# Two-layer trunk with four gated mixing branches and residual output projection

A Trainium2 kernel in Tile, and a series of changes to it. Each change is traced through the code, then its result is given.

The kernel streams weights from HBM through four `raw` buffers, splits each half-block into F32R high and low parts, and forms every projection from three TensorE matmuls per step in two `psg` tiles. Branch work (HGRN, selected attention, memory attention, retention) is written as generators that `stream.pump` advances after each half-block, at most one step per task and two productive steps per full pump, with up to four block-moving DMAs per tick. Intermediate tiles share the 18 slots of tag `g`, and branch matmuls use two `PB` tiles metered by `stream.bank` and `stream.free`. Each branch ends as a split pair that the gate stage multiplies with `wbr`, after which `wout` adds to the residual `xs`. Tile orders readers and writers, and a tag's tiles are first written in code order.

## The inputs

The reference program's inputs, by name, type and shape:

~~~text
x: float32 [1, 256, 2048]
mem: float32 [1, 256, 2048]
norm_g: float32 [2, 2048]
w_in: float32 [2, 2048, 15944]
qk_norm_g: float32 [2, 4, 128]
ret_norm_g: float32 [2, 4, 128]
hgrn_norm_g: float32 [2, 4, 128]
lb_logits: float32 [2, 4, 128]
w_mem_kv: float32 [2, 2048, 1024]
w_branch: float32 [2, 4, 512, 2048]
w_out: float32 [2, 2048, 2048]
~~~

## The kernel

This version passes the check below.

~~~python
from collections import deque
from contextlib import ExitStack
import numpy as np
import concourse.bass as bass
import concourse.tile as tile
from concourse import mybir
from concourse._compat import with_exitstack
F32 = mybir.dt.float32
F32R = mybir.dt.float32r
U8 = mybir.dt.uint8
AF = mybir.ActivationFunctionType
OP = mybir.AluOpType
AX = mybir.AxisListType
DM, S, L, W, NH, HD, CH = 2048, 256, 2, 512, 4, 128, 64
NIH, NID, TOPK = 8, 64, 64
EPS = 1e-6
ISQ = HD ** -0.5
NEG, TAKEN, BETWEEN = -3.0e38, -3.3e38, -3.1e38
O_AQ, O_AK, O_AV, O_AZ, O_QI, O_KI = 0, 512, 1024, 1536, 2048, 2560
O_BQ, O_BK, O_BV, O_BZ = 2632, 3144, 3656, 4168
O_CF, O_CI, O_CQ, O_CZ = 4680, 5192, 5704, 6216
O_MQ, O_MZ, O_G = 6728, 7240, 7752
INW = O_G + 4 * DM
BR_ORDER = (2, 0, 3, 1)
CHUNKS = (
    [(O_CF, 512), (O_CQ, 512), (O_CI, 512), (O_CZ, 512)]
    + [(O_QI, 256), (O_QI + 256, 328), (O_AQ, 512), (O_AK, 512), (O_AV, 512), (O_AZ, 512)]
    + [(O_MQ, 512), (O_MZ, 512), (O_BQ, 512), (O_BK, 512), (O_BV, 512), (O_BZ, 512)]
    + [(O_G + n * DM + d * 512, 512) for d in range(4) for n in BR_ORDER]
)
CHUNK_AT, _o = {}, 0
for _c, _n in CHUNKS:
    CHUNK_AT[_c] = _o
    _o += DM * _n
assert _o == DM * INW
C_ID, C_D, C_COS, C_SIN, C_LEV = 0, 32, 32 + 1536, 32 + 1536 + 256, 32 + 1536 + 512
QUADS, FROM = (2, 8), (0, 1, 2, 0, 1, 0)
C_END = C_LEV + 16 + 48 * len(QUADS)
def shape_constants():
    c = np.zeros((128, C_END), np.float32)
    s = np.arange(128) % 32
    c[:, C_ID:C_ID + 32] = s[:, None] == np.arange(32)[None, :]
    log_g = np.log1p(-np.exp2(-5.0 - np.arange(NH)))
    t = np.arange(S)
    dist = np.abs(t[None, :] - t[:, None])
    seen = (t[:, None] // CH) <= (t[None, :] // CH)
    dec = np.where(seen[:, None, :], np.exp(log_g[None, :, None] * dist[:, None, :]), 0.0) * ISQ
    c[:, C_D:C_D + 1024] = dec[:128].reshape(128, 1024)
    c[:, C_D + 1024:C_D + 1536] = dec[128:, :, 128:].reshape(128, 512)
    inv = np.float32(10000.0) ** (-np.arange(0, HD, 2, dtype=np.float32) / np.float32(HD))
    ang = t.astype(np.float32)[:, None] * inv[None, :]
    cos, sin = np.cos(ang), np.sin(ang)
    for i in range(2):
        r = slice(128 * i, 128 * i + 128)
        c[:, C_COS + 128 * i:C_COS + 128 * i + 128] = np.concatenate([cos[r], cos[r]], 1)
        c[:, C_SIN + 128 * i:C_SIN + 128 * i + 128] = np.concatenate([-sin[r], sin[r]], 1)
    c[:, C_LEV:C_LEV + 16] = s[:, None] == 2 * np.arange(16)[None, :]
    for i, m in enumerate(QUADS):
        at, block = np.divmod(np.arange(48), 6 * m)
        start = 4 * m * at + m * np.array(FROM)[block // m]
        c[:, C_LEV + 16 + 48 * i:C_LEV + 64 + 48 * i] = (s[:, None] >= start) & (s[:, None] < start + m)
    return c
class Task:
    def __init__(self, steps):
        self.steps, self.done, self.value = steps, False, None
    def step(self):
        try:
            return next(self.steps) is not BLOCKED
        except StopIteration as e:
            self.done, self.value = True, e.value
            return True
BLOCKED = object()
MEM_ORDER = (
    ((0, 0), (1, 0), (0, 1), (1, 1), (0, 2), (0, 3), (1, 2), (1, 3)),
    ((0, 0), (0, 1), (0, 2), (0, 3), (1, 0), (1, 1), (1, 2), (1, 3)),
)
PAIR_ORDER = ((0, 0), (0, 1), (0, 2), (1, 0), (1, 1), (1, 2), (0, 3), (1, 3))
GEN, HL, RAW = 18, 4, 4
MOVES, STEPS, BANKS, WARM = 4, 2, 2, 9
class Stream:
    def __init__(self):
        self.loaded = self.cut = self.used = self.ticks = self.idle = self.banks = 0
        self.owed = self.due = self.sent = 0
        self.raw, self.parts, self.tasks, self.moves = deque(), deque(), [], deque()
    def add(self, steps):
        t = Task(steps)
        self.tasks.append(t)
        return t
    def rest(self, n):
        until = self.ticks + n
        while self.ticks < until:
            yield BLOCKED
    def bank(self):
        while self.banks == BANKS:
            yield BLOCKED
        self.banks += 1
    def free(self):
        self.banks -= 1
    def tick(self, part=1.0):
        self.ticks += part
        self.owed = min(self.owed + MOVES * part, MOVES)
        while self.owed >= 1 and self.moves:
            self.owed -= 1
            self.sent += 1
            self.moves.popleft()(self.sent)
    def pump(self, part):
        self.tick(part)
        self.due = min(self.due + STEPS * part, STEPS)
        for t in list(self.tasks):
            if self.due < 1:
                break
            self.due -= t.step()
            if t.done:
                self.tasks.remove(t)
    def finish(self, t):
        while not t.done:
            moved = t.step()
            if t.done:
                self.tasks.remove(t)
            elif not moved:
                ahead = self.tasks[:self.tasks.index(t)]
                if not any(u.step() for u in ahead):
                    self.tick()
                    self.idle += 1
                    assert self.idle < 1000
                self.tasks = [u for u in self.tasks if not u.done]
        return t.value
def gemm_plan(wmem, win, wbr, wout):
    p = []
    def add(src, off, n, nb=4):
        p.extend((src, off + b * 512 * n, n) for b in range(nb))
    for l in range(L):
        p.extend((wmem, (2 * l + i) * DM * 512 + b * 512 * 512, 512) for i, b in MEM_ORDER[l])
    def pair(*at):
        p.extend((src, off + b * 512 * 512, 512) for (src, off), b in ((at[i], b) for i, b in PAIR_ORDER))
    for l in range(L):
        pair(*((win, l * DM * INW + CHUNK_AT[c]) for c in (O_CF, O_CQ)))
        for c, n in CHUNKS[2:16]:
            add(win, l * DM * INW + CHUNK_AT[c], n)
        for d in range(4):
            for n in BR_ORDER:
                add(win, l * DM * INW + CHUNK_AT[O_G + n * DM + d * 512], 512)
                add(wbr, ((l * 4 + n) * 4 + d) * W * 512, 512, 1)
        pair(*((wout, (l * 4 + c) * DM * 512) for c in range(2)))
        for c in range(2, 4):
            add(wout, (l * 4 + c) * DM * 512, 512)
    return p
def wait_for(box, key):
    while key not in box:
        yield BLOCKED
    return box[key]
@with_exitstack
def trunk(ctx: ExitStack, tc: tile.TileContext, x, xt, memt, ng, qkg, hg, lbl, win, wmem, wbr, wout,
          cf, out):
    nc = tc.nc
    te, ve, ac, po, sy = nc.tensor, nc.vector, nc.scalar, nc.gpsimd, nc.sync
    cst = ctx.enter_context(tc.tile_pool(name="cst", bufs=1))
    wpool = ctx.enter_context(tc.tile_pool(name="wpool", bufs=HL))
    gen = ctx.enter_context(tc.tile_pool(name="gen", bufs=GEN))
    xtp = ctx.enter_context(tc.tile_pool(name="xtp", bufs=8))
    sml = ctx.enter_context(tc.tile_pool(name="sml", bufs=24))
    psg = ctx.enter_context(tc.tile_pool(name="psg", bufs=2, space=bass.MemoryType.PSUM))
    psb = ctx.enter_context(tc.tile_pool(name="psb", bufs=2, space=bass.MemoryType.PSUM))
    def G(shape, name, dt=F32):
        return gen.tile(shape, dt, tag="g", name=name)
    def SM(n, name):
        return sml.tile([128, n], F32, tag="s", name=name)
    def PB(name):
        return psb.tile([128, 1024], F32, tag="pb", name=name)
    def dram(t, off, pitch, n):
        return bass.AP(tensor=t.tensor, offset=t.offset + off, ap=[[pitch, 128], [1, n]])
    xs = cst.tile([128, 2, DM], F32, name="xs")
    csb = cst.tile([128, C_END], F32, name="csb")
    msb = cst.tile([128, C_END - C_LEV], U8, name="msb")
    ones = cst.tile([128, 32], F32, name="ones")
    ngs = cst.tile([128, L, 16], F32, name="ngs")
    qks = cst.tile([128, L, 4], F32, name="qks")
    hgs = cst.tile([128, 2, W], F32, name="hgs")
    lbs = cst.tile([128, L, NH], F32, name="lbs")
    nhalf = cst.tile([128, 1], F32, name="nhalf")
    ident = csb[:, C_ID:C_ID + 32]
    ve.memset(nhalf, -0.5)
    ve.memset(ones, 1.0)
    plan = gemm_plan(wmem, win, wbr, wout)
    stream = Stream()
    def load(fine=False):
        src, off, n = plan[stream.loaded]
        raw = wpool.tile([128, 4, n], F32, tag="raw", name="raw", bufs=RAW)
        stream.loaded += 1
        stream.raw.append((raw, n))
        def part(a, b):
            sy.dma_start(raw[:, a:b, :].rearrange("p k n -> p (k n)"), dram(src, off + a * n, 4 * n, (b - a) * n))
        if fine:
            return part
        part(0, 4)
    def split_weights(fine=False, then=None):
        raw, n = stream.raw[0]
        j = stream.cut % 2
        hi = wpool.tile([128, 2, n], F32R, tag="hi", name="whi")
        lo = wpool.tile([128, 2, n], F32R, tag="lo", name="wlo")
        for a, b in [(0, 1), (1, 2)] if fine else [(0, 2)]:
            r = raw[:, 2 * j + a:2 * j + b, :]
            ac.copy(hi[:, a:b, :], r)
            ve.tensor_sub(lo[:, a:b, :], r, hi[:, a:b, :].bitcast(F32))
            if then and a == 0:
                then()
        stream.parts.append((hi, lo))
        stream.cut += 1
        if j:
            stream.raw.popleft()
            if stream.loaded < len(plan):
                load()
    def gemms(lhs, outs, n, names, tail=False, order=None, then=None):
        tiles = [psg.tile([128, 2, 512], F32, tag="pg", name=name) for name in names]
        nb = len(lhs)
        for o, b in order or [(o, b) for o in range(len(outs)) for b in range(nb)]:
            if isinstance(lhs[b], Task):
                lhs[b] = stream.finish(lhs[b])
            ah, al = lhs[b]
            ps, (src, off) = tiles[o], outs[o]
            assert plan[stream.used // 2] == (src, off + b * 512 * n, n)
            for j in range(2):
                wh, wl = stream.parts.popleft()
                steps = [(k, t) for k in range(2) for t in range(2)]
                if tail and b == nb - 1 and j:
                    steps.sort(key=lambda kt: kt[1])
                for k, t in steps:
                    c = slice(t * 128, t * 128 + 128)
                    first, last = b == 0 and j == 0 and k == 0, b == nb - 1 and j == 1 and k == 1
                    te.matmul(ps[:, t, :n], ah[:, 2 * j + k, c], wh[:, k, :], start=first, stop=False)
                    te.matmul(ps[:, t, :n], ah[:, 2 * j + k, c], wl[:, k, :], start=False, stop=False)
                    te.matmul(ps[:, t, :n], al[:, 2 * j + k, c], wh[:, k, :], start=False, stop=last)
                stream.used += 1
                stream.pump(n / 512)
                if stream.cut < 2 * len(plan):
                    split_weights()
            if then and b == nb - 1:
                then[o](ps)
        return tiles
    def gemm(lhs, src, off, n, name, tail=False):
        return gemms(lhs, [(src, off)], n, [name], tail)[0]
    def split(src, pool, tag, name):
        hi = pool.tile([128, 4, 256], F32R, tag=tag, name=name + "h")
        lo = pool.tile([128, 4, 256], F32R, tag=tag, name=name + "l")
        ac.copy(hi, src)
        ve.tensor_sub(lo, src, hi.bitcast(F32))
        return hi, lo
    def split_scaled(src, g, pool, tag, name):
        hi = pool.tile([128, 4, 256], F32R, tag=tag, name=name + "h")
        lo = pool.tile([128, 4, 256], F32R, tag=tag, name=name + "l")
        for k in range(4):
            ac.activation(hi[:, k, :], src[:, k, :], AF.Copy, scale=g[:, k:k + 1])
            ve.scalar_tensor_tensor(lo[:, k, :], src[:, k, :], g[:, k:k + 1], hi.bitcast(F32)[:, k, :],
                                    op0=OP.mult, op1=OP.subtract)
        return hi, lo
    def rsq(ss, n, scale, name):
        v = SM(n, name + "v")
        ve.tensor_scalar(v, ss, scale, EPS, op0=OP.mult, op1=OP.add)
        r = SM(n, name + "r")
        po.tensor_tensor(r, v, nhalf.to_broadcast([128, n]), op=OP.pow)
        return r
    def fold(cuts, nb, name):
        inner = G([128, nb, 128], name + "i")
        at = 0
        for shape, src in cuts:
            n = int(np.prod(shape))
            part = inner[:, at:at + n, :]
            if len(shape) == 2:
                part = part.rearrange("p (a b) c -> p a b c", a=shape[0])
            ve.transpose(part, src)
            at += n
        yield from stream.rest(1)
        whole = G([128, nb, 128], name)
        def move(q, a, b):
            q.dma_start(whole[b, :, a], inner[a, :, b])
        cut = [slice(32 * i, 32 * i + 32) for i in range(4)]
        left = [(a, b) for a in cut for b in cut]
        def moved(i):
            move((po, sy)[i % 2], *left.pop())
        stream.moves.extend([moved] * 16)
        while left:
            yield BLOCKED
        yield from stream.rest(3)
        return whole
    def transposed(src, name):
        u = yield from fold([((4, 2), src.rearrange("p t (h c) -> p h t c", h=4))], 8, name)
        return u.rearrange("p (h t) c -> p h (t c)", h=4)
    def evac(ps, rs, name, n=512):
        u = G([128, 2, n], name)
        for t in range(2):
            if rs is None:
                ac.copy(u[:, t, :], ps[:, t, :n])
            else:
                ac.activation(u[:, t, :], ps[:, t, :n], AF.Copy, scale=rs[:, t:t + 1])
        return u
    def bc(a, n):
        return a[:, :, None].to_broadcast([128, a.shape[1], n])
    def normed_t(ps, rs, g, name):
        u = evac(ps, rs, name + "u")
        def turn():
            sq = G([128, 2, 512], name + "sq")
            ac.activation(sq, u, AF.Square)
            yield
            ss = SM(8, name + "ss")
            ve.reduce_sum(ss, sq.rearrange("p t (h d) -> p (t h) d", h=4), axis=AX.X)
            r = rsq(ss, 8, 1.0 / HD, name)
            yield
            qn = u.rearrange("p t (h d) -> p (t h) d", h=4)
            ve.tensor_mul(qn, qn, bc(r, HD))
            yield
            pt = yield from transposed(u, name + "pt")
            ac.activation(pt, pt, AF.Copy, scale=g)
            return pt
        return turn()
    def gate_path(ps, rs, name):
        sg = G([128, 2, 512], name + "sg")
        zs = G([128, 2, 512], name + "zs")
        for t in range(2):
            ac.activation(sg[:, t, :], ps[:, t, :], AF.Sigmoid, scale=rs[:, t:t + 1])
            ve.scalar_tensor_tensor(zs[:, t, :], ps[:, t, :], rs[:, t:t + 1], sg[:, t, :],
                                    op0=OP.mult, op1=OP.mult)
        return zs
    def branch_t(y, name):
        u = yield from transposed(y, name + "pt")
        return split(u, gen, "g", name)
    def head_norm(ps, zs, g, name):
        v = ps.rearrange("p (a d) -> p a d", a=8)
        zg = G([128, 2, 512], name + "zg")
        ve.tensor_tensor(zg, zs, g[:, None, :].to_broadcast([128, 2, W]), op=OP.mult)
        sq = G([128, 8, 128], name + "sq")
        ac.activation(sq, v, AF.Square)
        yield
        ss = SM(8, name + "ss")
        ve.reduce_sum(ss, sq, axis=AX.X)
        r = rsq(ss, 8, 1.0 / HD, name)
        yield
        y1 = G([128, 8, 128], name + "y1")
        ve.tensor_mul(y1, v, bc(r, HD))
        stream.free()
        y = G([128, 2, 512], name + "y")
        ve.tensor_tensor(y, y1.rearrange("p (t h) d -> p t (h d)", t=2), zg, op=OP.mult)
        yield
        return (yield from branch_t(y, name))
    def attend(box, names, keys, name):
        qt = yield from wait_for(box, names[0])
        kt = yield from wait_for(box, names[1])
        masks = None
        if names[4] is not None:
            masks = yield from wait_for(box, names[4])
        y = G([128, 2, 512], name + "y")
        for t in range(2):
            nk = keys[t]
            nb = nk // 128
            yield from stream.bank()
            lg = PB(f"{name}lg{t}")[:, :4 * nk].rearrange("p (h s) -> p h s", h=4)
            for h in range(4):
                te.matmul(lg[:, h, :], qt[:, h, t * 128:t * 128 + 128], kt[:, h, :nk], start=True, stop=True)
            yield
            if masks is not None:
                lm = G([128, 4, nk], f"{name}lm{t}")
                ve.tensor_add(lm, lg, masks[t][:, None, :].to_broadcast([128, 4, nk]))
                lg = lm
                stream.free()
            mx = SM(4, f"{name}mx{t}")
            ve.reduce_max(mx, lg, axis=AX.X)
            nm = SM(4, f"{name}nm{t}")
            ve.tensor_scalar(nm, mx, -ISQ, None, op0=OP.mult)
            yield
            p = G([128, 4, nk], f"{name}p{t}")
            sm = SM(4, f"{name}sm{t}")
            for h in range(4):
                ac.activation(p[:, h, :], lg[:, h, :], AF.Exp, bias=nm[:, h:h + 1], scale=ISQ,
                              accum_out=sm[:, h:h + 1])
            if masks is None:
                stream.free()
            yield
            rc = SM(4, f"{name}rc{t}")
            ve.reciprocal(rc, sm)
            pt = yield from fold([((4 * nb,), p.rearrange("p h (b s) -> p (h b) s", b=nb))], 4 * nb, f"{name}pT{t}")
            pt = pt.rearrange("p (h b) s -> p h (b s)", h=4)
            v = yield from wait_for(box, names[2])
            yield
            yield from stream.bank()
            ov = PB(f"{name}ov{t}")[:, :512].rearrange("p (h d) -> p h d", h=4)
            for h in range(4):
                for b in range(nb):
                    te.matmul(ov[:, h, :], pt[:, h, b * 128:b * 128 + 128], v[:, b, h * 128:h * 128 + 128],
                              start=b == 0, stop=b == nb - 1)
            yield
            on = G([128, 4, 128], f"{name}on{t}")
            ve.tensor_mul(on, ov, bc(rc, HD))
            stream.free()
            zs = yield from wait_for(box, names[3])
            ve.tensor_tensor(y[:, t, :], on.rearrange("p h d -> p (h d)"), zs[:, t, :], op=OP.mult)
            yield
        yield
        return (yield from branch_t(y, name))
    def selection(qi0, qi1, name):
        wv = SM(16, name + "w").rearrange("p (t h) -> p t h", t=2)
        ve.tensor_scalar(wv, qi1[:, :, 320:328], NIH ** -0.5, None, op0=OP.mult)
        kk = G([128, 2, 2, 64], name + "kk")
        ac.copy(kk, qi1[:, :, None, 256:320].to_broadcast([128, 2, 2, 64]))
        yield
        kit = yield from fold([((2,), kk.rearrange("p t a d -> p t (a d)"))], 2, name + "kt")
        kit = kit.rearrange("p t s -> p (t s)")
        qit = yield from fold([((2, 2), u[:, :, :256].rearrange("p t (b c) -> p b t c", b=2)) for u in (qi0, qi1)],
                              8, name + "qt")
        qit = qit.rearrange("p (b t) s -> p b (t s)", b=4)
        masks = []
        for t in range(2):
            nk = 128 * (t + 1)
            per = 1024 // nk
            sc = G([128, nk], f"{name}sc{t}")
            for g in range(8 // per):
                yield
                yield from stream.bank()
                ps = PB(f"{name}rp{t}{g}").rearrange("p (h s) -> p h s", h=per)
                for h in range(g * per, g * per + per):
                    j = (h % 2) * (per // 2) + (h % per) // 2
                    q = slice((h % 2) * 64, (h % 2) * 64 + 64)
                    te.matmul(ps[:, j, :], qit[q, h // 2, t * 128:t * 128 + 128], kit[q, :nk],
                              start=True, stop=True)
                rl = G([128, per, nk], f"{name}rl{t}{g}")
                ac.activation(rl, ps, AF.Relu, scale=NID ** -0.5)
                stream.free()
                for h in range(g * per, g * per + per):
                    j = (h % 2) * (per // 2) + (h % per) // 2
                    if h == 0:
                        ve.tensor_scalar(sc, rl[:, j, :], wv[:, t, h:h + 1], None, op0=OP.mult)
                    else:
                        ve.scalar_tensor_tensor(sc, rl[:, j, :], wv[:, t, h:h + 1], sc, op0=OP.mult, op1=OP.add)
            ve.memset(sc[0:64, nk - 64:nk], NEG)
            m8 = [SM(8, f"{name}m8{t}{i}") for i in range(2)]
            for i in range(TOPK // 8):
                yield
                ve.max(m8[i % 2], sc)
                ve.match_replace(sc, m8[i % 2], sc, TAKEN)
            mk = G([128, nk], f"{name}mk{t}")
            ve.tensor_scalar(mk, sc, BETWEEN, -1.0e30, op0=OP.is_gt, op1=OP.mult)
            masks.append(mk)
        return masks
    def rope_t(ps, rs, name):
        a = G([128, 2, 512], name + "a")
        b = G([128, 2, 512], name + "b")
        for t in range(2):
            pv = ps[:, t, :].rearrange("p (h d) -> p h d", h=4)
            av = a[:, t, :].rearrange("p (h d) -> p h d", h=4)
            bv = b[:, t, :].rearrange("p (h d) -> p h d", h=4)
            ct = csb[:, C_COS + 128 * t:C_COS + 128 * t + 128][:, None, :].to_broadcast([128, 4, 128])
            st = csb[:, C_SIN + 128 * t:C_SIN + 128 * t + 128][:, None, :].to_broadcast([128, 4, 128])
            ve.scalar_tensor_tensor(av, pv, rs[:, t:t + 1], ct, op0=OP.mult, op1=OP.mult)
            for lo, hi in ((0, 64), (64, 0)):
                ve.scalar_tensor_tensor(bv[:, :, lo:lo + 64], pv[:, :, hi:hi + 64], rs[:, t:t + 1],
                                        st[:, :, lo:lo + 64], op0=OP.mult, op1=OP.mult)
        ve.tensor_tensor(a, a, b, op=OP.add)
        def turn():
            yield
            return (yield from transposed(a, name + "pt"))
        return turn()
    def mix_values(blocks, v, name):
        ps = PB(name + "o").rearrange("p (t h d) -> p t h d", t=2, h=4)
        a00, a01, a11 = blocks
        for h in range(4):
            d = slice(h * 128, h * 128 + 128)
            te.matmul(ps[:, 0, h, :], a00(h), v[:, 0, d], start=True, stop=True)
        for h in range(4):
            d = slice(h * 128, h * 128 + 128)
            te.matmul(ps[:, 1, h, :], a01(h), v[:, 0, d], start=True, stop=False)
            te.matmul(ps[:, 1, h, :], a11(h), v[:, 1, d], start=False, stop=True)
        return ps.rearrange("p t h d -> p (t h d)")
    def retention_scores(qt, kt, name):
        yield from stream.bank()
        p0 = PB(name + "s0").rearrange("p (h t) -> p h t", h=4)
        for h in range(4):
            te.matmul(p0[:, h, :], kt[:, h, 0:128], qt[:, h, :], start=True, stop=True)
        s0 = G([128, 4, 256], name + "s0s")
        ve.tensor_mul(s0, p0, csb[:, C_D:C_D + 1024].rearrange("p (h t) -> p h t", h=4))
        stream.free()
        yield
        yield from stream.bank()
        p1 = PB(name + "s1")[:, :512].rearrange("p (h t) -> p h t", h=4)
        for h in range(4):
            te.matmul(p1[:, h, :], kt[:, h, 128:256], qt[:, h, 128:256], start=True, stop=True)
        s1 = G([128, 4, 128], name + "s1s")
        ve.tensor_mul(s1, p1, csb[:, C_D + 1024:C_D + 1536].rearrange("p (h t) -> p h t", h=4))
        stream.free()
        return (lambda h: s0[:, h, 0:128]), (lambda h: s0[:, h, 128:256]), (lambda h: s1[:, h, :])
    def hgrn_scores(uf, uq, lb, olb, name):
        f = yield from transposed(uf, name + "f")
        ac.activation(f, f, AF.Sigmoid)
        for h in range(4):
            ve.tensor_scalar(f[:, h, :], f[:, h, :], olb[:, h:h + 1], lb[:, h:h + 1], op0=OP.mult, op1=OP.add)
        yield
        kd = G([128, 4, 256], name + "k")
        ve.tensor_scalar(kd, f, -1.0, 1.0, op0=OP.mult, op1=OP.add)
        q0 = yield from transposed(uq, name + "q0")
        qd = G([128, 4, 256], name + "q")
        ve.tensor_mul(qd, q0, f)
        yield
        kf, qf = (u.rearrange("p h t -> p (h t)") for u in (kd, qd))
        tot = f.rearrange("p h t -> p (h t)")
        def decayed(m, tot):
            nb = 512 // m
            tv = tot.rearrange("p (b two) -> p b two", two=2)
            qv = qf.rearrange("p (b two j) -> p b two j", two=2, j=m)
            kv = kf.rearrange("p (b two j) -> p b two j", two=2, j=m)
            ve.tensor_mul(qv[:, :, 1, :], qv[:, :, 1, :], tv[:, :, 0:1].to_broadcast([128, nb, m]))
            ve.tensor_mul(kv[:, :, 0, :], kv[:, :, 0, :], tv[:, :, 1:2].to_broadcast([128, nb, m]))
            if m == 64:
                return None
            nt = G([128, nb], f"{name}T{m}")
            ve.tensor_mul(nt, tv[:, :, 0], tv[:, :, 1])
            return nt
        strips = [slice(32 * i, 32 * i + 32) for i in range(4)]
        def eight(mask, *shape):
            return mask[:, None].to_broadcast([128, 8, *shape])
        own = G([128, 1024], name + "own")
        ve.tensor_mul(own, q0.rearrange("p h t -> p (h t)"), kf)
        yield
        near = G([128, 512], name + "near")
        ve.tensor_mul(near, qf.rearrange("p (b two) -> p b two", two=2)[:, :, 1],
                      kf.rearrange("p (b two) -> p b two", two=2)[:, :, 0])
        a = G([128, 8, 128], name + "A")
        po.memset(a, 0.0)
        yield from stream.rest(2)
        yield from stream.bank()
        ps = PB(name + "dg")
        for i, st in enumerate(strips):
            te.matmul(ps[st, 0:256].rearrange("p (g t) -> p g t", g=8), ones,
                      own.rearrange("p (g i t) -> p g i t", g=8, i=4)[:, :, i, :], start=True, stop=True)
        for i, st in enumerate(strips):
            te.matmul(ps[st, 512:640].rearrange("p (g t) -> p g t", g=8), ones,
                      near.rearrange("p (g i t) -> p g i t", g=8, i=4)[:, :, i, :], start=True, stop=True)
        in32 = G([128, 8, 32], name + "in")
        ve.tensor_mul(in32, ps[:, 0:256].rearrange("p (g t) -> p g t", g=8), eight(ident, 32))
        ve.copy_predicated(in32.rearrange("p g (b two) -> p g b two", two=2)[:, :, :, 1], eight(msb[:, 0:16], 16),
                           ps[:, 512:640].rearrange("p (g b) -> p g b", g=8))
        stream.free()
        yield
        tot = decayed(1, tot)
        for i, m in enumerate(QUADS):
            n = 8 // m
            yield
            mask = msb[:, 16 + 48 * i:64 + 48 * i].rearrange("p (n x) -> p n x", n=n)
            vs = []
            for half in range(2):
                qv = qf[:, 512 * half:512 * half + 512].rearrange("p (n b j) -> p n b j", b=4, j=m)
                dv = tot.rearrange("p (h n b) -> p h n b", h=2, b=4)[:, half]
                vt = G([128, 16 * n, 6, m], f"{name}V{half}")
                ac.copy(vt[:, :, 0:3, :], qv[:, :, 1:4, :])
                ve.tensor_mul(vt[:, :, 3:5, :], qv[:, :, 2:4, :],
                              dv[:, :, 1:3, None].to_broadcast([128, 16 * n, 2, m]))
                ve.tensor_mul(vt[:, :, 5, :], vt[:, :, 4, :], dv[:, :, 1:2].to_broadcast([128, 16 * n, m]))
                vs.append(vt.rearrange("p (g n) b j -> p g (n b j)", g=4))
            yield from stream.rest(2)
            yield from stream.bank()
            ps = PB(f"{name}l{i}")[:, :384].rearrange("p (g c) -> p g c", g=8)
            for g in range(8):
                for i, st in enumerate(strips):
                    te.matmul(ps[st, g, :], kd[:, g // 2, (g % 2) * 128 + 32 * i:(g % 2) * 128 + 32 * i + 32],
                              vs[g // 4][:, g % 4, 48 * i:48 * i + 48], start=True, stop=True)
            pv = ps.rearrange("p g (n x) -> p g n x", n=n)
            av = in32.rearrange("p g (n x) -> p g n x", n=n)
            for t0, at, w in ((1, 0, 3), (2, 3, 2), (3, 5, 1)):
                ve.copy_predicated(av[:, :, :, t0 * m:], eight(mask[:, :, at * m:(at + w) * m], n, w * m),
                                   pv[:, :, :, at * m:(at + w) * m])
            stream.free()
            yield
            tot = decayed(m, tot)
            yield
            tot = decayed(2 * m, tot)
        yield
        for st in strips:
            ve.tensor_copy(a[st, :, st], in32[st])
        vs = []
        for half in range(2):
            qv = qf[:, 512 * half:512 * half + 512].rearrange("p (n b j) -> p n b j", b=4, j=32)
            dv = tot.rearrange("p (h n b) -> p h n b", h=2, b=4)[:, half]
            vt = G([128, 4, 6, 32], f"{name}V{half}")
            ac.copy(vt[:, :, 0:4:3, :], qv[:, :, 1:3, :])
            ac.copy(vt[:, :, 5, :], qv[:, :, 3, :])
            ve.tensor_mul(vt[:, :, 1:5:3, :], qv[:, :, 2:4, :], dv[:, :, 1:3, None].to_broadcast([128, 4, 2, 32]))
            ve.tensor_mul(vt[:, :, 2, :], vt[:, :, 4, :], dv[:, :, 1:2].to_broadcast([128, 4, 32]))
            vs.append(vt.rearrange("p g b j -> p g (b j)"))
        yield from stream.rest(2)
        yield from stream.bank()
        ps = PB(name + "l2").rearrange("p (g t) -> p g t", g=8)
        for g in range(8):
            for i, (c, w) in enumerate(((0, 96), (96, 64), (160, 32))):
                te.matmul(ps[strips[i], g, 128 - w:], kd[:, g // 2, (g % 2) * 128 + 32 * i:(g % 2) * 128 + 32 * i + 32],
                          vs[g // 4][:, g % 4, c:c + w], start=True, stop=True)
        for i, w in enumerate((96, 64, 32)):
            ac.copy(a[strips[i], :, 128 - w:], ps[strips[i], :, 128 - w:])
        stream.free()
        yield
        tot = decayed(32, tot)
        yield
        decayed(64, tot)
        yield from stream.rest(3)
        yield from stream.bank()
        ps = PB(name + "x")[:, :512].rearrange("p (h t) -> p h t", h=4)
        for h in range(4):
            te.matmul(ps[:, h, :], kd[:, h, 0:128], qd[:, h, 128:256], start=True, stop=True)
        ax = G([128, 4, 128], name + "AX")
        ac.copy(ax, ps)
        stream.free()
        return (lambda h: a[:, 2 * h, :]), (lambda h: ax[:, h, :]), (lambda h: a[:, 2 * h + 1, :])
    def split_pieces(hi, lo, raw, cuts):
        for k0, k1 in cuts:
            ac.copy(hi[:, k0:k1, :], raw[:, k0:k1, :])
            ve.tensor_sub(lo[:, k0:k1, :], raw[:, k0:k1, :], hi[:, k0:k1, :].bitcast(F32))
    def split_later(raw, after, name):
        yield from stream.rest(after)
        return split(raw, gen, "g", name)
    warm = G([128, 128], "warm")
    ve.memset(warm, 0.0)
    heat = PB("heat")
    for i in range(WARM):
        te.matmul(heat[:, :128], warm, warm, start=True, stop=True)
    memr = [G([128, 4, 256], "memr") for b in range(4)]
    ac.dma_start(memr[0][:, 0:1, :], memt[:, 0:1, :])
    for i in range(2):
        part = load(True)
        for k in range(4):
            part(k, k + 1)
            if i == 0 and k in (1, 2):
                sy.dma_start(memr[0][:, k:2 * k, :], memt[:, k:2 * k, :])
    sy.dma_start(memr[1], memt[:, 4:8, :])
    load()
    load()
    for b in (2, 3):
        sy.dma_start(memr[b], memt[:, 4 * b:4 * b + 4, :])
    hi = G([128, 4, 256], "memh", F32R)
    lo = G([128, 4, 256], "meml", F32R)
    ve.tensor_copy(hi[:, 0:1, :], memr[0][:, 0:1, :])
    def rest_of_pair():
        ve.tensor_sub(lo[:, 0:1, :], memr[0][:, 0:1, :], hi[:, 0:1, :].bitcast(F32))
        split_pieces(hi, lo, memr[0], [(1, 2)])
    split_weights(True, rest_of_pair)
    split_pieces(hi, lo, memr[0], [(2, 4)])
    for i in range(3):
        split_weights(True)
    memx = [(hi, lo)] + [stream.add(split_later(memr[b], 3 * b - 2, "mem")) for b in range(1, 4)]
    box = {}
    def keep(key, steps):
        box[key] = yield from steps
    def first_constants():
        yield from stream.rest(1)
        sy.dma_start(ngs, ng)
        sy.dma_start(csb[:, :C_D], cf[:, :C_D])
        yield from stream.rest(2)
        sy.dma_start(qks, qkg)
        sy.dma_start(lbs, lbl)
    def first_turned(b):
        yield from stream.rest(3 + 4 * b)
        raw = G([128, 4, 256], "xr")
        sy.dma_start(raw, xt[:, 4 * b:4 * b + 4, :])
        yield from stream.rest(7)
        return split_scaled(raw, ngs[:, 0, 4 * b:4 * b + 4], xtp, "xt", f"x0{b}")
    ssq0 = SM(8, "ssq0")
    def first_squares(c):
        yield from stream.rest(19 + 2 * c)
        sy.dma_start(xs[:, :, c * 512:c * 512 + 512], x[:, :, c * 512:c * 512 + 512])
        yield from stream.rest(7)
        for t in range(2):
            sq = G([128, 512], "xsq")
            ac.activation(sq, xs[:, t, c * 512:c * 512 + 512], AF.Square,
                          accum_out=ssq0[:, t * 4 + c:t * 4 + c + 1])
    def last_constants():
        yield from stream.rest(27)
        sy.dma_start(csb[:, C_D:], cf[:, C_D:])
        yield from stream.rest(7)
        po.tensor_copy(msb, csb[:, C_LEV:C_END])
        lower_bounds()
    lbv = cst.tile([128, L, NH], F32, name="lbv")
    olb = cst.tile([128, L, NH], F32, name="olb")
    def lower_bounds():
        mx, e, sm = SM(4, "lbm"), SM(8, "lbe").rearrange("p (l h) -> p l h", l=2), SM(4, "lbsum")
        ve.tensor_max(mx, lbs[:, 0, :], lbs[:, 1, :])
        for l in range(L):
            ve.tensor_sub(e[:, l, :], lbs[:, l, :], mx)
        ac.activation(e, e, AF.Exp)
        ve.tensor_add(sm, e[:, 0, :], e[:, 1, :])
        ve.reciprocal(sm, sm)
        for l in range(L):
            ve.tensor_mul(e[:, l, :], e[:, l, :], sm)
        ve.tensor_sub(lbv[:, 0, :], e[:, 0, :], e[:, 0, :])
        ve.tensor_add(sm, e[:, 0, :], e[:, 1, :])
        ve.tensor_sub(lbv[:, 1, :], sm, e[:, 0, :])
        ve.tensor_scalar(olb, lbv, -1.0, 1.0, op0=OP.mult, op1=OP.add)
    def rms(ssq, l):
        s2 = SM(2, f"ss{l}")
        ve.reduce_sum(s2, ssq.rearrange("p (t c) -> p t c", t=2), axis=AX.X)
        return rsq(s2, 2, 1.0 / DM, f"rs{l}")
    def scale_of(ssq, ready, l):
        while not all(t.done for t in ready):
            yield BLOCKED
        return rms(ssq, l)
    stream.add(first_constants())
    xh = [stream.add(first_turned(b)) for b in range(4)]
    rs = stream.add(scale_of(ssq0, [stream.add(first_squares(c)) for c in range(4)], 0))
    stream.add(last_constants())
    for l in range(L):
        def keys_of(ps, l=l):
            stream.add(keep(f"mk{l}", normed_t(ps, None, qks[:, l, 3:4], f"mk{l}")))
        def values_of(ps, l=l):
            box[f"mv{l}"] = evac(ps, None, f"mv{l}")
        gemms(memx, [(wmem, (2 * l + i) * DM * 512) for i in range(2)], 512, ["mk", "mv"], order=MEM_ORDER[l],
              then=[keys_of, values_of])
    for l in range(L):
        sy.dma_start(hgs.rearrange("p a b -> p (a b)"), hg[l].partition_broadcast(128))
        def proj(c0, n=512, name="u"):
            return gemm(xh, win, l * DM * INW + CHUNK_AT[c0], n, name)
        def key(n, l=l):
            return f"{n}{l}"
        def mixed(scores, v, z, g, name):
            sc = yield from wait_for(box, key(scores))
            vt = yield from wait_for(box, key(v))
            zs = yield from wait_for(box, key(z))
            yield
            yield from stream.bank()
            return (yield from head_norm(mix_values(sc, vt, name), zs, g, name + "n"))
        def retain():
            q = yield from wait_for(box, key("bq"))
            k = yield from wait_for(box, key("bk"))
            return (yield from retention_scores(q, k, "b"))
        br = {}
        early = []
        def scaled(name, l=l):
            def take(ps):
                if isinstance(early[0], Task):
                    early[0] = stream.finish(early[0])
                early.append(evac(ps, early[0], name))
            return take
        early.append(rs)
        gemms(xh, [(win, l * DM * INW + CHUNK_AT[c]) for c in (O_CF, O_CQ)], 512, ["u", "u"], order=PAIR_ORDER,
              then=[scaled("uf"), scaled("uq")])
        rs, uf, uq = early
        stream.add(keep(key("cs"), hgrn_scores(uf, uq, lbv[:, l, :], olb[:, l, :], "c")))
        br[2] = stream.add(mixed("cs", "ci", "cz", hgs[:, 1, :], "c"))
        box[key("ci")] = evac(proj(O_CI), rs, "ci")
        box[key("cz")] = gate_path(proj(O_CZ), rs, "cz")
        qi0 = evac(proj(O_QI, 256), rs, "qi0", 256)
        qi1 = evac(proj(O_QI + 256, 328), rs, "qi1", 328)
        stream.add(keep(key("ix"), selection(qi0, qi1, "ix")))
        stream.add(keep(key("aq"), normed_t(proj(O_AQ), rs, qks[:, l, 0:1], "aq")))
        stream.add(keep(key("ak"), normed_t(proj(O_AK), rs, qks[:, l, 1:2], "ak")))
        br[0] = stream.add(attend(box, [key(n) for n in ("aq", "ak", "av", "az", "ix")], (128, 256), "a"))
        box[key("av")] = evac(proj(O_AV), rs, "av")
        box[key("az")] = gate_path(proj(O_AZ), rs, "az")
        stream.add(keep(key("mq"), normed_t(proj(O_MQ), rs, qks[:, l, 2:3], "mq")))
        br[3] = stream.add(attend(box, [key("mq"), f"mk{l}", f"mv{l}", key("mz"), None], (256, 256), "m"))
        box[key("mz")] = gate_path(proj(O_MZ), rs, "mz")
        stream.add(keep(key("bq"), rope_t(proj(O_BQ), rs, "bq")))
        stream.add(keep(key("bk"), rope_t(proj(O_BK), rs, "bk")))
        stream.add(keep(key("bs"), retain()))
        br[1] = stream.add(mixed("bs", "bv", "bz", hgs[:, 0, :], "b"))
        box[key("bv")] = evac(proj(O_BV), rs, "bv")
        box[key("bz")] = gate_path(proj(O_BZ), rs, "bz")
        def merged(acc, d):
            u = yield from transposed(acc, "mgp")
            return split(u, gen, "g", f"mg{d}")
        mg = []
        for d in range(4):
            acc = G([128, 2, 512], f"acc{d}")
            for i, n in enumerate(BR_ORDER):
                pg = proj(O_G + n * DM + d * 512)
                gt = G([128, 2, 512], "gate")
                for t in range(2):
                    ac.activation(gt[:, t, :], pg[:, t, :], AF.Sigmoid, scale=rs[:, t:t + 1])
                if isinstance(br[n], Task):
                    br[n] = stream.finish(br[n])
                pb = gemm([br[n]], wbr, ((l * 4 + n) * 4 + d) * W * 512, 512, "bw")
                if i == 0:
                    ve.tensor_mul(acc, pb, gt)
                else:
                    ve.tensor_mul(gt, pb, gt)
                    ve.tensor_tensor(acc, acc, gt, op=OP.add)
            mg.append(stream.add(merged(acc, d)))
        def turned(c, xc, nssq, l=l):
            u = yield from transposed(xc, "xp")
            r = split_scaled(u, ngs[:, l + 1, 4 * c:4 * c + 4], xtp, "xt", f"x1{c}")
            for t in range(2):
                sq = G([128, 512], "xsq")
                ac.activation(sq, xc[:, t, :], AF.Square, accum_out=nssq[:, t * 4 + c:t * 4 + c + 1])
            return r
        if l + 1 < L:
            nssq = SM(8, "ssq1")
        nx = []
        def added(c, l=l):
            def take(ps):
                for t in range(2):
                    xc = xs[:, t, c * 512:c * 512 + 512]
                    ve.tensor_add(xc, ps[:, t, :], xc)
                    if l == L - 1:
                        sy.dma_start(out[:, t, c * 512:c * 512 + 512], xc)
                if l + 1 < L:
                    nx.append(stream.add(turned(c, xs[:, :, c * 512:c * 512 + 512], nssq)))
            return take
        wo = [(wout, (l * 4 + c) * DM * 512) for c in range(4)]
        gemms(mg, wo[:2], 512, ["wo", "wo"], order=PAIR_ORDER, then=[added(0), added(1)])
        for c in (2, 3):
            added(c)(gemm(mg, *wo[c], 512, "wo", tail=l == L - 1 and c == 3))
        if l + 1 < L:
            xh, rs = nx, stream.add(scale_of(nssq, list(nx), 1))
def _cols(w, chunks):
    parts = [w[:, c:c + n].reshape(-1, 4, 128, n).transpose(0, 2, 1, 3).reshape(-1) for c, n in chunks]
    return np.concatenate(parts)
def _layout(inputs):
    a = {k: np.asarray(v) for k, v in inputs.items()}
    flat = [(c, 512) for c in range(0, DM, 512)]
    x = a["x"][0]
    r = {
        "x": x.reshape(2, 128, DM).transpose(1, 0, 2),
        "xt": x.T.reshape(16, 128, S).transpose(1, 0, 2),
        "memt": a["mem"][0].T.reshape(16, 128, S).transpose(1, 0, 2),
        "ng": a["norm_g"].reshape(L, 16, 128).transpose(2, 0, 1),
        "qkg": a["qk_norm_g"].transpose(2, 0, 1),
        "hg": np.stack([a["ret_norm_g"].reshape(L, W), a["hgrn_norm_g"].reshape(L, W)], 1).reshape(L, 2 * W),
        "lbl": a["lb_logits"].transpose(2, 0, 1),
        "win": np.concatenate([_cols(a["w_in"][l], CHUNKS) for l in range(L)]),
        "wmem": np.concatenate([_cols(a["w_mem_kv"][l], flat[:2]) for l in range(L)]),
        "wbr": np.concatenate([_cols(a["w_branch"][l, n], flat) for l in range(L) for n in range(4)]),
        "wout": np.concatenate([_cols(a["w_out"][l], flat) for l in range(L)]),
    }
    r["cf"] = shape_constants()
    return {k: np.ascontiguousarray(v) for k, v in r.items()}
def kernel(**inputs):
    import concourse.bacc as bacc
    from concourse.bass_utils import run_bass_kernel_spmd
    nc = bacc.Bacc("TRN2", target_bir_lowering=False, num_devices=1)
    arrays, args = {}, []
    for name, v in _layout(inputs).items():
        arrays[f"in_{name}"] = v
        args.append(nc.dram_tensor(f"in_{name}", v.shape, mybir.dt.from_np(v.dtype), kind="ExternalInput").ap())
    args.append(nc.dram_tensor("out_0", (128, 2, DM), F32, kind="ExternalOutput").ap())
    with tile.TileContext(nc, schedule_with_timeline_sim=True) as tc:
        with tc.manual_schedule(engines=None):
            trunk(tc, *args)
    r = run_bass_kernel_spmd(nc, [arrays], core_ids=[0])
    got = r.results[0]["out_0"]
    return np.ascontiguousarray(got.transpose(1, 0, 2)).reshape(1, S, DM)
~~~

## The check

Each version is built for the chip and then run in the instruction-level simulator with its race detector on. The run must end, and the outputs must be finite and agree with the reference within bounds. A version can fail by a data race (a PSUM bank conflict among them), a semaphore race, a deadlock, NaN or inf, wrong values, a read of memory that it has not written, or a refusal by the build. The simulator fills memory that was never written with NaN and refuses most reads of bytes that still belong to an earlier tile. Tile gives a tile its slot at its first write; tiles of one tag take their slots in the order in which the code first writes them, while other ready work may be reordered; a deadlock over slots is found when the kernel is built.

## Change 1, to the kernel above

~~~diff
--- before.py
+++ after.py
@@ -295,6 +295,16 @@
         return u
     def bc(a, n):
         return a[:, :, None].to_broadcast([128, a.shape[1], n])
+    def halved(src, name):
+        n = src.shape[2]
+        hi, lo = G([128, 4, n], name + "hi", F32R), G([128, 4, n], name + "lo", F32R)
+        ac.copy(hi, src)
+        yield
+        ve.tensor_sub(lo, src, hi.bitcast(F32))
+        return hi, lo
+    def triple(out, w, x):
+        for i, (a, b) in enumerate(((0, 0), (0, 1), (1, 0))):
+            te.matmul(out, w[a], x[b], start=i == 0, stop=i == 2)
     def normed_t(ps, rs, g, name):
         u = evac(ps, rs, name + "u")
         def turn():
@@ -348,13 +358,22 @@
         if names[4] is not None:
             masks = yield from wait_for(box, names[4])
         y = G([128, 2, 512], name + "y")
+        ks = None
         for t in range(2):
             nk = keys[t]
             nb = nk // 128
+            if nk == 256:
+                qs = yield from halved(qt[:, :, t * 128:t * 128 + 128], f"{name}q{t}")
+                if ks is None:
+                    ks = yield from halved(kt, name + "k")
+                yield
             yield from stream.bank()
             lg = PB(f"{name}lg{t}")[:, :4 * nk].rearrange("p (h s) -> p h s", h=4)
             for h in range(4):
-                te.matmul(lg[:, h, :], qt[:, h, t * 128:t * 128 + 128], kt[:, h, :nk], start=True, stop=True)
+                if nk == 256:
+                    triple(lg[:, h, :], [u[:, h, :] for u in qs], [u[:, h, :] for u in ks])
+                else:
+                    te.matmul(lg[:, h, :], qt[:, h, t * 128:t * 128 + 128], kt[:, h, :nk], start=True, stop=True)
             yield
             if masks is not None:
                 lm = G([128, 4, nk], f"{name}lm{t}")
@@ -469,10 +488,13 @@
             te.matmul(ps[:, 1, h, :], a11(h), v[:, 1, d], start=False, stop=True)
         return ps.rearrange("p t h d -> p (t h d)")
     def retention_scores(qt, kt, name):
+        ks = yield from halved(kt[:, :, 0:128], name + "k")
+        qs = yield from halved(qt, name + "q")
+        yield
         yield from stream.bank()
         p0 = PB(name + "s0").rearrange("p (h t) -> p h t", h=4)
         for h in range(4):
-            te.matmul(p0[:, h, :], kt[:, h, 0:128], qt[:, h, :], start=True, stop=True)
+            triple(p0[:, h, :], [u[:, h, :] for u in ks], [u[:, h, :] for u in qs])
         s0 = G([128, 4, 256], name + "s0s")
         ve.tensor_mul(s0, p0, csb[:, C_D:C_D + 1024].rearrange("p (h t) -> p h t", h=4))
         stream.free()
~~~

The change adds `halved` and `triple`, which split operands into F32R high and low parts, and uses three matmuls per head for 256-key logits in `attend` and for `p0` in `retention_scores`. Two things are to be checked: whether the 18 slots of tag `g` always free in time for the new `hi` and `lo` tiles, and whether heads sharing a PSUM bank in `lg` and `p0` keep their sums.

Each `halved` call takes two slots, and `triple` is the last reader of its results. In layer 0, when `rope_t` runs for `bk`, these are live: `mv0`, `mk1`, `mv1`; the c branch's two halves; `av`, a's `zs`, `y` and turned `p`; `mq`, m's `zs`, its two `ks` halves and fold `inner`; and `bq`'s `inner` and `whole`. That is 16; `a` and `b` make 18, which is `GEN`.

When branch a is split, 17 are live, four of them `retention_scores` halves. The split's `hi` takes the last slot and `lo` waits on VectorE. The four halves' remaining reader, `triple` for `p0`, is on TensorE, needs nothing from that subtraction and has a free `PB` bank, so four slots return. Layer 1 holds no later layer's keys or values: two fewer.

A head that `triple` fills in `lg` or `p0` is 256 fp32, so two share a 2 KiB bank. `triple` finishes one head before the next starts. By the Trainium skill's PSUM page, a starting matmul clears bits, not data; finished sums stay.

Verdict: it passes the check.

Result: the version passed the check.

## Change 2, on top of change 1

~~~diff
--- before.py
+++ after.py
@@ -488,13 +488,10 @@
             te.matmul(ps[:, 1, h, :], a11(h), v[:, 1, d], start=False, stop=True)
         return ps.rearrange("p t h d -> p (t h d)")
     def retention_scores(qt, kt, name):
-        ks = yield from halved(kt[:, :, 0:128], name + "k")
-        qs = yield from halved(qt, name + "q")
-        yield
         yield from stream.bank()
         p0 = PB(name + "s0").rearrange("p (h t) -> p h t", h=4)
         for h in range(4):
-            triple(p0[:, h, :], [u[:, h, :] for u in ks], [u[:, h, :] for u in qs])
+            te.matmul(p0[:, h, :], kt[:, h, 0:128], qt[:, h, :], start=True, stop=True)
         s0 = G([128, 4, 256], name + "s0s")
         ve.tensor_mul(s0, p0, csb[:, C_D:C_D + 1024].rearrange("p (h t) -> p h t", h=4))
         stream.free()
~~~

The change returns the first score block of `retention_scores` to one F32 matmul per head, leaving `halved` and `triple` only in `attend`. Two things are to be checked: whether tag `g` of `gen` can always give slots to `qs` and to `ks`, which branch m holds over both passes of `attend`, and whether `p0` reads `kt` and `qt` while their slots are still theirs.

In `attend`, `qs` takes two slots per 256-key pass and `ks` two until the second pass's logits. Layer 0's pass t = 1 of branch a starts with 14 live; `aq` and `ak` die as their halves are made, so the count goes no higher than 17 up to m's first `hi`. It peaks at `rope_t` for `bk`: three memory tiles, two c halves, four tiles of a, five of m (two being `ks`) and two of `bq`'s fold are 16, and `a` and `b` make 18. `b` dies in the final add, so `bk`'s fold `inner` is again the eighteenth. Layer 1 holds two fewer.

`retain` gets `qt` and `kt` after `wait_for` on `bq` and `bk`, which `keep` stores once the folds return. In the pump where it starts, m's last `triple` calls come first and free four halves, leaving 11; `s0` is the twelfth. `kt` and `qt` have later readers in the `p1` matmuls, so their slots outlast `p0`. Each head of `p0` is one matmul with `start=True, stop=True`, so nothing accumulates across heads.

Verdict: it passes the check.

Result: the version passed the check.

## Change 3, on top of change 1

This one passes the check and is taken as given; a later change starts from it.

~~~diff
--- before.py
+++ after.py
@@ -370,10 +370,7 @@
             yield from stream.bank()
             lg = PB(f"{name}lg{t}")[:, :4 * nk].rearrange("p (h s) -> p h s", h=4)
             for h in range(4):
-                if nk == 256:
-                    triple(lg[:, h, :], [u[:, h, :] for u in qs], [u[:, h, :] for u in ks])
-                else:
-                    te.matmul(lg[:, h, :], qt[:, h, t * 128:t * 128 + 128], kt[:, h, :nk], start=True, stop=True)
+                te.matmul(lg[:, h, :], qt[:, h, t * 128:t * 128 + 128], kt[:, h, :nk], start=True, stop=True)
             yield
             if masks is not None:
                 lm = G([128, 4, nk], f"{name}lm{t}")
~~~

## Change 4, to the kernel above

~~~diff
--- before.py
+++ after.py
@@ -295,7 +295,25 @@
         return u
     def bc(a, n):
         return a[:, :, None].to_broadcast([128, a.shape[1], n])
-    def normed_t(ps, rs, g, name):
+    def halved(pt, name, g, whole, parts):
+        hi = G([128, 4, parts.stop - parts.start], name + "hi", F32R)
+        lo = G([128, 4, parts.stop - parts.start], name + "lo", F32R)
+        if g is None:
+            ac.copy(hi, pt[:, :, parts])
+        else:
+            ac.activation(hi, pt[:, :, parts], AF.Copy, scale=g)
+        yield
+        if g is None:
+            ve.tensor_sub(lo, pt[:, :, parts], hi.bitcast(F32))
+            return pt, hi, lo
+        ve.scalar_tensor_tensor(lo, pt[:, :, parts], g, hi.bitcast(F32), op0=OP.mult, op1=OP.subtract)
+        if whole is not None:
+            ac.activation(pt[:, :, whole], pt[:, :, whole], AF.Copy, scale=g)
+        return pt, hi, lo
+    def triple(out, w, x):
+        for i, (a, b) in enumerate(((0, 0), (0, 1), (1, 0))):
+            te.matmul(out, w[a], x[b], start=i == 0, stop=i == 2)
+    def normed_t(ps, rs, g, name, *cuts):
         u = evac(ps, rs, name + "u")
         def turn():
             sq = G([128, 2, 512], name + "sq")
@@ -309,8 +327,7 @@
             ve.tensor_mul(qn, qn, bc(r, HD))
             yield
             pt = yield from transposed(u, name + "pt")
-            ac.activation(pt, pt, AF.Copy, scale=g)
-            return pt
+            return (yield from halved(pt, name, g, *cuts))
         return turn()
     def gate_path(ps, rs, name):
         sg = G([128, 2, 512], name + "sg")
@@ -354,7 +371,12 @@
             yield from stream.bank()
             lg = PB(f"{name}lg{t}")[:, :4 * nk].rearrange("p (h s) -> p h s", h=4)
             for h in range(4):
-                te.matmul(lg[:, h, :], qt[:, h, t * 128:t * 128 + 128], kt[:, h, :nk], start=True, stop=True)
+                if nk == 128:
+                    te.matmul(lg[:, h, :], qt[0][:, h, t * 128:t * 128 + 128], kt[0][:, h, :nk], start=True, stop=True)
+                else:
+                    c = t * 128 + 128 - S
+                    c = slice(c + qt[1].shape[2] - 128, c + qt[1].shape[2])
+                    triple(lg[:, h, :], [u[:, h, c] for u in qt[1:]], [u[:, h, :] for u in kt[1:]])
             yield
             if masks is not None:
                 lm = G([128, 4, nk], f"{name}lm{t}")
@@ -439,7 +461,7 @@
             ve.tensor_scalar(mk, sc, BETWEEN, -1.0e30, op0=OP.is_gt, op1=OP.mult)
             masks.append(mk)
         return masks
-    def rope_t(ps, rs, name):
+    def rope_t(ps, rs, name, n):
         a = G([128, 2, 512], name + "a")
         b = G([128, 2, 512], name + "b")
         for t in range(2):
@@ -455,7 +477,8 @@
         ve.tensor_tensor(a, a, b, op=OP.add)
         def turn():
             yield
-            return (yield from transposed(a, name + "pt"))
+            pt = yield from transposed(a, name + "pt")
+            return (yield from halved(pt, name, None, None, slice(0, n)))
         return turn()
     def mix_values(blocks, v, name):
         ps = PB(name + "o").rearrange("p (t h d) -> p t h d", t=2, h=4)
@@ -472,7 +495,7 @@
         yield from stream.bank()
         p0 = PB(name + "s0").rearrange("p (h t) -> p h t", h=4)
         for h in range(4):
-            te.matmul(p0[:, h, :], kt[:, h, 0:128], qt[:, h, :], start=True, stop=True)
+            triple(p0[:, h, :], [u[:, h, :] for u in kt[1:]], [u[:, h, :] for u in qt[1:]])
         s0 = G([128, 4, 256], name + "s0s")
         ve.tensor_mul(s0, p0, csb[:, C_D:C_D + 1024].rearrange("p (h t) -> p h t", h=4))
         stream.free()
@@ -480,7 +503,7 @@
         yield from stream.bank()
         p1 = PB(name + "s1")[:, :512].rearrange("p (h t) -> p h t", h=4)
         for h in range(4):
-            te.matmul(p1[:, h, :], kt[:, h, 128:256], qt[:, h, 128:256], start=True, stop=True)
+            te.matmul(p1[:, h, :], kt[0][:, h, 128:256], qt[0][:, h, 128:256], start=True, stop=True)
         s1 = G([128, 4, 128], name + "s1s")
         ve.tensor_mul(s1, p1, csb[:, C_D + 1024:C_D + 1536].rearrange("p (h t) -> p h t", h=4))
         stream.free()
@@ -702,7 +725,7 @@
     stream.add(last_constants())
     for l in range(L):
         def keys_of(ps, l=l):
-            stream.add(keep(f"mk{l}", normed_t(ps, None, qks[:, l, 3:4], f"mk{l}")))
+            stream.add(keep(f"mk{l}", normed_t(ps, None, qks[:, l, 3:4], f"mk{l}", None, slice(0, 256))))
         def values_of(ps, l=l):
             box[f"mv{l}"] = evac(ps, None, f"mv{l}")
         gemms(memx, [(wmem, (2 * l + i) * DM * 512) for i in range(2)], 512, ["mk", "mv"], order=MEM_ORDER[l],
@@ -743,16 +766,16 @@
         qi0 = evac(proj(O_QI, 256), rs, "qi0", 256)
         qi1 = evac(proj(O_QI + 256, 328), rs, "qi1", 328)
         stream.add(keep(key("ix"), selection(qi0, qi1, "ix")))
-        stream.add(keep(key("aq"), normed_t(proj(O_AQ), rs, qks[:, l, 0:1], "aq")))
-        stream.add(keep(key("ak"), normed_t(proj(O_AK), rs, qks[:, l, 1:2], "ak")))
+        stream.add(keep(key("aq"), normed_t(proj(O_AQ), rs, qks[:, l, 0:1], "aq", slice(0, 128), slice(128, 256))))
+        stream.add(keep(key("ak"), normed_t(proj(O_AK), rs, qks[:, l, 1:2], "ak", slice(0, 128), slice(0, 256))))
         br[0] = stream.add(attend(box, [key(n) for n in ("aq", "ak", "av", "az", "ix")], (128, 256), "a"))
         box[key("av")] = evac(proj(O_AV), rs, "av")
         box[key("az")] = gate_path(proj(O_AZ), rs, "az")
-        stream.add(keep(key("mq"), normed_t(proj(O_MQ), rs, qks[:, l, 2:3], "mq")))
+        stream.add(keep(key("mq"), normed_t(proj(O_MQ), rs, qks[:, l, 2:3], "mq", None, slice(0, 256))))
         br[3] = stream.add(attend(box, [key("mq"), f"mk{l}", f"mv{l}", key("mz"), None], (256, 256), "m"))
         box[key("mz")] = gate_path(proj(O_MZ), rs, "mz")
-        stream.add(keep(key("bq"), rope_t(proj(O_BQ), rs, "bq")))
-        stream.add(keep(key("bk"), rope_t(proj(O_BK), rs, "bk")))
+        stream.add(keep(key("bq"), rope_t(proj(O_BQ), rs, "bq", 256)))
+        stream.add(keep(key("bk"), rope_t(proj(O_BK), rs, "bk", 128)))
         stream.add(keep(key("bs"), retain()))
         br[1] = stream.add(mixed("bs", "bv", "bz", hgs[:, 0, :], "b"))
         box[key("bv")] = evac(proj(O_BV), rs, "bv")
~~~

The change splits queries and keys into F32R parts where `normed_t` and `rope_t` produce them, passes tuples through `box`, and uses `triple` for 256-key logits and `p0`. Two things are to be checked: whether `hi` and `lo`, held from producer to consumer, fit the 18 slots of tag `g` without a circular wait, and whether each slice of `pt`, `hi` and `lo` holds the scaled columns its matmul reads.

The memory loop runs for both layers first, so `hi`, `lo` and values of each layer hold six slots. When `proj(O_AZ)` ends in layer 0, `aq` and `ak` hold `pt`, `hi` and `lo` each, six more. The c branch holds two halves, `av` one, `selection` its first `mk` and second `sc`. That is 17; `sg` in `gate_path` is the eighteenth, and `zs` has no slot.

`sg` is freed only after the instructions that write `zs`. `sc` is freed by writing the second `mk`, later in tag order. `attend` needs that mask, six `max` rounds away, so its matmuls on `aq` and `ak` stand behind six halves of `O_MQ`. Four halves are cut ahead; the fifth's `ve.tensor_sub` is behind `zs` on VectorE, a strict FIFO by the Trainium skill's PSUM page. `av` and the first `mk` wait on `attend`, the c halves on the gates, the memory tiles on branch m and layer 1. The circle is closed.

The slices are right: `aq`'s halves hold columns 128 to 256, read as `slice(0, 128)`, and `pt` is scaled after `lo`.

Verdict: it deadlocks.

Result: the version deadlocked.

~~~text
DeadlockException: Deadlock detected!
Tile azzs_2755 (needed by I-2757, InstTensorScalarPtr from kernel.py::337) is waiting for a slot of tag 'g' of pool 'gen' (bufs=18); all of that tag's slots are held by akhi_2725, aklo_2726, akpt_2469, aqhi_2492, aqlo_2493, aqpt_2227, av_2549, azsg_2754, cnh_2615, cnl_2616, ixmk0_2643, ixsc1_2645, mk0hi_671, mk0lo_672, mk1hi_974, mk1lo_975, mv0_496, mv1_858.
Tile raw_2797 (needed by I-2798, InstDMACopy from kernel.py::192) is waiting for a slot of tag 'raw' (without tag= or offset=, a tile's tag is its name) of pool 'wpool' (bufs=4); all of that tag's slots are held by raw_2597, raw_2650, raw_2709, raw_2752.
If the tiles on a line above must be live at the same time, raise bufs= for their tag or give some of them another tag.
[cut]
~~~

## Change 5, on top of change 3

~~~diff
--- before.py
+++ after.py
@@ -358,15 +358,9 @@
         if names[4] is not None:
             masks = yield from wait_for(box, names[4])
         y = G([128, 2, 512], name + "y")
-        ks = None
         for t in range(2):
             nk = keys[t]
             nb = nk // 128
-            if nk == 256:
-                qs = yield from halved(qt[:, :, t * 128:t * 128 + 128], f"{name}q{t}")
-                if ks is None:
-                    ks = yield from halved(kt, name + "k")
-                yield
             yield from stream.bank()
             lg = PB(f"{name}lg{t}")[:, :4 * nk].rearrange("p (h s) -> p h s", h=4)
             for h in range(4):
~~~

The change deletes the `halved` calls that filled `qs` and `ks` in `attend`, leaving the split and `triple` only in the first block of `retention_scores`. Two things are to be checked: whether tag `g` has slots for the four split tiles in `retention_scores` while `qt` and `kt` stay live for `p1`, and whether `attend` issues its logits only after `qt`, `kt` and a `PB` bank are available.

`retention_scores` makes `ks` and `qs`, four tiles, over three steps. In layer 0 the others live at the fourth tile are `mv0`, `mk1`, `mv1`; the c branch's two halves; m's `zs`, `y`, fold `inner` and `whole`; branch a's turned output; and `bq`, `bk`, `bv`. That is 13, and 13 + 4 = 17 of `GEN` = 18. The next step's `triple` calls free the four before `s0` is first written. `kt` and `qt` are among the 13 and keep their slots until the `p1` matmuls, their last readers. Layer 1 has no later layer's keys and values, so two fewer.

`attend` passes `wait_for` for `names[0]` and `names[1]` only after `keep` has stored them, which follows `ac.activation(pt, pt, AF.Copy, scale=g)`; Tile orders the logit matmuls behind that write. `stream.bank()` yields while `banks == BANKS`, and `BANKS` is 2, the `bufs` of `psb`. A pass frees its logit bank after `lm`, or after the four exps without masks, and only then takes one for `ov`, so one pass never holds both.

Verdict: it passes the check.

Result: the version passed the check.
